# A change to a kernel

A Trainium2 kernel in raw Bass. Each change is traced through the code before it is run; then its result is given, and at the end why.

## The inputs

From the reference program:

~~~python
D_MODEL = 1024
BATCH = 1
SEQ = 512
DEPTH = 1
DEC_BATCH = 8
DEC_SEQ = 1
PAST_LEN = 4096
PAGE_SIZE = 128
HEAD_DIM = 64
W_MIX = D_MODEL
W_ATT = W_MIX // 2
W_MLSTM = W_MIX - W_ATT
H_ATT = W_ATT // HEAD_DIM
H_MLSTM = W_MLSTM // HEAD_DIM
DILATIONS = ((128, 1), (512, 4), (2048, 16))
MAX_WINDOW = 2048
ATT_BLOCK = 128
ROPE_THETA = 10000.0
CONV_W = 4
MLSTM_CHUNK = 64
PEER_HEADS = 8
PEER_NKEYS = 128
PEER_EXPERTS = PEER_NKEYS * PEER_NKEYS
PEER_DKEY = 256
PEER_TOPK = 16
PEER_BLOCK = 256
PROJ_SIZES = (W_ATT, W_ATT, W_ATT, 2 * W_MLSTM, W_MLSTM, 2 * H_MLSTM, W_MLSTM)
PROJ = sum(PROJ_SIZES)
EPS = 1e-6
NEG = -1e30
kernel_name = 'hymba_dilated_mlstm_peer_step'
_drawn_inputs = setup_inputs
def setup_inputs(seed: int = 0) -> dict:
    key = jax.random.key(seed)
    ks = jax.random.split(key, 24)
    f32 = jnp.float32
    def nrm(k, shape, scale):
        return scale * jax.random.normal(k, shape, f32)
    wb = min(MAX_WINDOW, PAST_LEN)
    forget_bias = jnp.linspace(3.0, 6.0, H_MLSTM, dtype=f32)
    b_gates = jnp.concatenate([nrm(ks[8], (DEPTH, H_MLSTM), 0.1),
                               forget_bias[None, :] + nrm(ks[9], (DEPTH, H_MLSTM), 0.1)], axis=-1)
    return {
        'x_prompt': nrm(ks[0], (BATCH, SEQ, D_MODEL), 1.0),
        'x_sample': nrm(ks[1], (DEC_BATCH, DEC_SEQ, D_MODEL), 1.0),
        'cache_attn_k': nrm(ks[2], (DEPTH, DEC_BATCH, wb, H_ATT, HEAD_DIM), 1.0),
        'cache_attn_v': nrm(ks[3], (DEPTH, DEC_BATCH, wb, H_ATT, HEAD_DIM), 1.0),
        'state_mlstm_C': nrm(ks[4], (DEPTH, DEC_BATCH, H_MLSTM, HEAD_DIM, HEAD_DIM), 0.1),
        'state_mlstm_n': nrm(ks[5], (DEPTH, DEC_BATCH, H_MLSTM, HEAD_DIM), 0.1),
        'state_mlstm_m': nrm(ks[6], (DEPTH, DEC_BATCH, H_MLSTM), 0.5),
        'state_mlstm_conv': nrm(ks[7], (DEPTH, DEC_BATCH, CONV_W - 1, 2 * W_MLSTM), 1.0),
        'norm1_g': 1.0 + nrm(ks[10], (DEPTH, D_MODEL), 0.02),
        'w_in': nrm(ks[11], (DEPTH, D_MODEL, PROJ), D_MODEL ** -0.5),
        'att_qnorm_g': 1.0 + nrm(ks[12], (DEPTH, HEAD_DIM), 0.02),
        'att_knorm_g': 1.0 + nrm(ks[13], (DEPTH, HEAD_DIM), 0.02),
        'b_gates': b_gates,
        'mlstm_conv_w': nrm(ks[14], (DEPTH, CONV_W, 2 * W_MLSTM), CONV_W ** -0.5),
        'mlstm_conv_b': nrm(ks[15], (DEPTH, 2 * W_MLSTM), 0.02),
        'mlstm_norm_g': 1.0 + nrm(ks[16], (DEPTH, W_MLSTM), 0.02),
        'w_out': nrm(ks[17], (DEPTH, W_MIX, D_MODEL), W_MIX ** -0.5),
        'norm2_g': 1.0 + nrm(ks[18], (DEPTH, D_MODEL), 0.02),
        'peer_w_query': nrm(ks[19], (DEPTH, D_MODEL, PEER_HEADS * PEER_DKEY), D_MODEL ** -0.5),
        'peer_qnorm_g': 1.0 + nrm(ks[20], (DEPTH, PEER_DKEY), 0.02),
        'peer_subkeys': nrm(ks[21], (DEPTH, PEER_HEADS, 2, PEER_NKEYS, PEER_DKEY // 2), (PEER_DKEY // 2) ** -0.5),
        'peer_u': nrm(ks[22], (DEPTH, PEER_EXPERTS, D_MODEL), D_MODEL ** -0.5),
        'peer_v': nrm(ks[23], (DEPTH, PEER_EXPERTS, D_MODEL), PEER_HEADS ** -0.5),
    }
def setup_inputs(seed=0):
    import zlib
    import numpy as np
    out = dict(_drawn_inputs(seed))
    spreads = {}
    factors = {'att_qnorm_g': 7.507,
     'att_knorm_g': 2.824,
     'mlstm_norm_g': 2.905,
     'norm2_g': 3.147,
     'peer_qnorm_g': 3.573}
    for name, (base, spread) in spreads.items():
        noise = np.random.default_rng([zlib.crc32(name.encode()), seed]).standard_normal(out[name].shape)
        drawn = base * np.exp(spread * noise) if base else spread * noise
        out[name] = jnp.asarray(drawn.astype(out[name].dtype))
    for name, factor in factors.items():
        out[name] = (out[name] * factor).astype(out[name].dtype)
    return out
~~~

## The kernel

This version passes the check below. Parts that the changes do not touch are left out, as marked.

~~~python
import math
import concourse.bass as bass
from concourse import mybir
F32 = mybir.dt.float32
BF16 = mybir.dt.bfloat16
U32 = mybir.dt.uint32
ALU = mybir.AluOpType
ACT = mybir.ActivationFunctionType
AX = mybir.AxisListType
P = 128
D = 1024
KT = D // P
SEQ = 512
DB = 8
NT = SEQ + DB
HALF = NT // 2
NPT = SEQ // P
NTT = NPT + 1
H = 8
DH = 64
WID = H * DH
# ... lines 22 to 32 left out
GATED = SEQ - P
# ... lines 34 to 65 left out
AT_V = 111
AT_PREPARE = 116
def gate_pairs_at(n):
    return [pair for pair in (2 * (n - AT_GATES), 2 * (n - AT_GATES) + 1) if 0 <= pair < NPAIRS]
# ... lines 70 to 76 stand in the diff
WGROUPS = ["mqk0", "mqk1", "q", "k", "v", "mv", "mo", "wo0", "wo1", "wq0", "wq1", "wq2", "wq3"]
def rows(i):
    return P if i < NPT else DB
def queries_before(h):
# ... lines 81 to 87 stand in the diff
    u = [("n1", f) for f in range(2)]
    u += [("gg",)]
    u += [("mqk", c, f) for c in range(8) for f in range(2)] + [("rt",)]
    u += [("q", i) for i in range(NPT)] + [("qk8",)] + [(g, i) for g in ("k", "v") for i in range(NPT)]
    u += [("vm8",), ("sq",), ("sk",)]
# ... lines 93 to 95 left out
    u += [("mo", 0), ("sS",), ("mo", 1), ("sP",), ("mo", 2), ("mo", 3), ("S", *att[0]), ("S", *att[1])]
    for n in range(0, len(att), 2):
        u += [("S", *at) for at in att[n + 2:n + 4]] + [("PT", *at) for at in att[n:n + 2]]
# ... lines 99 to 117 left out
def trunk_and_peer(nc, I, O):
# ... lines 119 to 122 left out
    pa = nc.alloc_psum_tensor("psum", [P, 8, 512], F32)
# ... lines 124 to 141 left out
    def emptied(eng, key):
        n = place[key]
        eng.wait_ge(free[n % RING], n // RING + 1)
# ... lines 145 to 156 left out
    tables = put("tables", [P, 4, GATED], BF16, c0)
# ... lines 158 to 172 left out
    PTs = put("PTs", [P, 192], F32, c0 + 6912)
    dP = put("dP", [64, H], F32, c0 + 7680)
    Pd = put("Pd", [DB, H], F32, c0 + 7712)
    k0 = c0 + 4 * NT * 4
    const = put("const", [P, C_END], F32, k0)
    par = put("par", [P, P_END], F32, k0 + C_END * 4)
# ... lines 179 to 188 left out
    causal = const[:, C_CAUSAL:C_CAUSAL + P]
# ... lines 190 to 197 left out
    qrow = [put(f"qrow{b}", [P, WID], F32, hs0 + 8192 + 2048 * b) for b in range(3)]
    nM = [put(f"nM{h}", [P, SEQ], F32, B0 + 8320 + 2048 * h if h < 4 else hs0 + 2048 * (h - 4)) for h in range(H)]
# ... lines 200 to 217 left out
    dtok = put("dtok", [DB, WID], F32, C0 + 14336)
    ktok = put("ktok", [P, NPT, WID], F32, E0 + 10240)
    dm = [put(f"dm{b}", [P, NPT, P], F32, at) for b, at in enumerate((C0 + 10240, E0 + 18432))]
    F0 = E0 + 20480
    zv = put("zv", [P, NTT, WID], F32, F0)
    Cst = put("Cst", [DH + 1, H, DH], F32, F0 + 4096)
    sgo = put("sgo", [P, NTT, WID], F32, F0 + 10240)
# ... lines 225 to 315 left out
    gbank = [pa[:, 4 + b, :] for b in range(4)]
    ybank = [pa[:, m, :] for m in range(KT)]
    d_qk = nc.dram_tensor("d_qk", (2, DB, WID), F32).ap()
    d_v = nc.dram_tensor("d_v", (DB, WID), F32).ap()
    d_q = nc.dram_tensor("d_q", (DB, WID), F32).ap()
    d_n = nc.dram_tensor("d_n", (H, SEQ), F32).ap()
# ... lines 322 to 335 left out
    dve, act_o, pool_o = sems("dve_order act_order pool_order")
# ... lines 337 to 339 left out
    rope_done, new_done, kp_out, vp_out, m_out = sems("rope_done new_done kp_out vp_out m_out")
    att_exp, att_inv, att_pv, att_out = sems(
        "att_exp att_inverse att_pv att_out")
    ml_diag, ml_exp, ml_wk, ml_norm = sems("ml_diag ml_exp ml_wk ml_norm")
    q_in = [sem(f"query_row_in{b}") for b in range(3)]
    n_in = [sem(f"row_maxima_in{half}") for half in range(2)]
# ... lines 346 to 348 left out
    k_used, s_neg, s_exp, s_prob, v_weighted, v_used = sems(
        "k_used s_neg s_exp s_prob v_weighted v_used")
# ... lines 351 to 353 left out
    g_sub, g_exp, tb_done, tb_high = sems("g_sub g_exp tb_done tb_high")
    qz_zero, s_used, rank_steps, one_hot, looked = sems("qz_zero scores_used rank_steps one_hot_ranks looked_up")
    tb_made, tb_read, gl_one, gl_L, gl_mm, gl_ev = sems(
        "tb_made tb_read gl_one gl_L gl_mm gl_ev")
# ... lines 358 to 360 left out
    uhi_done, ulo_done, vhi_done, vlo_done = sems("uhi_done ulo_done vhi_done vlo_done")
# ... lines 362 to 365 left out
    t_weighed, t_added = sems("tile_weighed tile_added")
    gu_in, w_stored = ([sem(f"{n}{b}") for b in range(2)] for n in ("gates_up_in", "w_stored"))
    ww_in = [sem(f"w_in_again{b}") for b in range(WRING)]
# ... lines 369 to 375 stand in the diff
        def __init__(self, eng, order):
            self.eng, self.order, self.count = eng, order, {}
        def __call__(self, ins, signal=None):
# ... lines 379 to 382 left out
        def release(self, ins, key):
            release(ins, key)
            emptied(self.eng, key)
    ATT = [(i, h) for i in range(NPT) for h in range(H)]
    UNITS = [(h, i, P) for h in range(H) for i in range(NPT)] + [(H, NPT, DB * H)]
    TILE = [(P, H * TOPK)] * NPT + [(DB * H, TOPK)]
    LASTS = {"mqk0": ("mqk", 3, 1), "mqk1": ("mqk", 7, 1), "wo0": ("wo", 3, 1), "wo1": ("wo", 7, 1)}
    LASTS.update(q=("qk8",), k=("k", NPT - 1), v=("vm8",), mv=("mv", NPT - 1), mo=("mo", NPT - 1))
# ... lines 391 to 393 left out
    def cache_arrived(eng, m):
        loads = sum(cache_slot(n) == cache_slot(m) for n in range(m + 1))
        eng.wait_ge(kv_in[cache_slot(m)], 48 * loads)
        return kv[cache_slot(m)]
# ... lines 398 to 402 left out
    with nc.allow_non_contiguous_dma(reason="a few hundred small elements of the decode batch"), block as blk:
        @blk.sync
        def _(sp):
            for k in range(0, KT, 2):
                sp.dma_start(xT[:, k:k + 2, :], I["xT"][:, k:k + 2, :]).then_inc(x_in[k // 2], 16)
                if k == 0:
                    sp.dma_start(par[:, :], I["par"]).then_inc(par_in, 16)
# ... lines 410 to 429 left out
            def load_query(b):
                sp.dma_start(qrow[b % 3][:, :], d_q[b].partition_broadcast(P)).then_inc(q_in[b % 3], 16)
# ... lines 432 to 456 left out
            sp.wait_ge(n_in[0], 64)
# ... lines 458 to 461 left out
            def load_u(g):
                if g >= 2:
                    sp.wait_ge(ulo_done, 4 * (g - 1))
# ... lines 465 to 511 left out
            for n in range(NKEYS):
# ... lines 513 to 539 left out
                if n == NKEYS - GC - 2:
                    sp.wait_ge(ulo_done, 4 * (NG - 1))
# ... lines 542 to 554 left out
        def _(pool):
# ... lines 556 to 558 left out
            for c in range(8):
                for f in range(2):
                    emptied(pool, ("mqk", c, f))
# ... lines 562 to 572 left out
            pool.dma_start(d_n, nrow[:, 0:SEQ]).then_inc(scr_g, 16)
# ... lines 574 to 576 left out
            emptied(pool, ("sq",))
            emptied(pool, ("sk",))
            for t in range(2):
                pool.dma_start(d_qk[t], qks[t][:, :]).then_inc(scr_qk, 16)
            emptied(pool, ("vm8",))
# ... lines 582 to 598 left out
            for key in [("v", i) for i in range(NPT)] + [("vm8",)]:
                emptied(pool, key)
            pool.wait_ge(k_used, DB)
            for i in range(NPT):
                pool.dma_start(O["vp"][i], zv[:, i, :]).then_inc(vp_out, 16)
            pool.dma_start(O["vs"], zv[0:DB, NPT, :]).then_inc(vp_out, 16)
            pool.wait_ge(rope_done, 2 * NTT)
# ... lines 606 to 621 stand in the diff
            pool.dma_start(O["np"], Cst[DH:DH + 1, :, :]).then_inc(Cp_out, 16)
# ... lines 623 to 629 stand in the diff
            pool.memset(qss[:, :], 0.0)
            pool.memset(qz[:, :, :, :], 0.0)
            pool.memset(qzsq[:, :, :, :], 0.0).then_inc(qz_zero, 1)
            for s, v in ((m_out, 16), (vp_out, VP_OUT), (kp_out, KP_OUT), (Cp_out, CP_OUT), (ms_out, MS_OUT)):
                pool.wait_ge(s, v)
            for u, (h, i, r) in enumerate(UNITS):
                P4 = lambda x: x.then_inc(pool_o, 1)
                pool.wait_ge(one_hot, u + 1)
                P4(pool.tensor_copy(ixf[0:r, :, :], ixs[u % 4][0:r, :, :]))
                pool.wait_ge(pool_o, SQUARES + 5 * u + 1)
                P4(pool.tensor_tensor(picked[0:r], eq[u % 2][0:r], ixf[0:r, :, :].unsqueeze(3).to_broadcast(
                    [r, 2, TOPK, TOPK]), ALU.mult))
                for n, (src, dst) in enumerate(((picked, fold8), (fold8, fold4), (fold4, fold2))):
                    w = 8 >> n
                    pool.wait_ge(pool_o, SQUARES + 5 * u + 2 + n)
                    P4(pool.tensor_tensor(dst[0:r], src[0:r, :, 0:w, :], src[0:r, :, w:2 * w, :], ALU.add))
                pool.wait_ge(pool_o, SQUARES + 5 * u + 5)
                pool.tensor_tensor(idx[0:r, i, :, (h % H) * TOPK:(h % H + 1) * TOPK], fold2[0:r, :, 0, :],
                                   fold2[0:r, :, 1, :], ALU.add).then_inc(looked, 1)
                pool.wait_ge(looked, u + 1)
# ... lines 650 to 684 left out
        def _(act):
# ... lines 686 to 689 left out
            for k in range(KT):
                act.wait_ge(x_in[k // 2], 16)
                A(hT[:, k, :], xT[:, k, :], ACT.Copy, scale=par[:, P_G1 + k:P_G1 + k + 1]).then_inc(h_done, 1)
# ... lines 693 to 710 left out
            emptied(act, ("rt",))
            for i in range(NPT):
                bk = arrived(act, ("v", i))
                release(A(zv[:, i, :], bk[:, :], ACT.Copy, scale=token_rms[:, i:i + 1]), ("v", i))
# ... lines 715 to 718 left out
            def output_gate(i):
                bk = arrived(act, ("mo", i))
                release(A(sgo[0:rows(i), i, :], bk[0:rows(i), :], ACT.Sigmoid, scale=token_rms[0:rows(i), i:i + 1]),
                        ("mo", i))
            bk = arrived(act, ("vm8",))
            A(zv[0:DB, NPT, :], bk[0:DB, :], ACT.Copy, scale=token_rms[0:DB, NPT:NTT])
            release(A(mv1[0:DB, NPT, :, 0:DH], bk[COLT:COLT + DB, :].rearrange("p (h d) -> p h d", h=H), ACT.Copy,
                      scale=token_rms[0:DB, NPT:NTT]), ("vm8",))
# ... lines 727 to 748 left out
            def attended(i):
                act.wait_ge(att_pv, H // 2 * (i + 1))
                if i == 0:
                    act.wait_ge(v_used, NPT)
                A(mixA[:, :, i * P:(i + 1) * P], acc[i % 2][:, :].rearrange("p (c t) -> p c t", c=4), ACT.Copy
# ... lines 754 to 760 stand in the diff
                        emptied(act, ("ST", h - 2, k))
                if 0 in parts:
                    for j in range(NPT - 1):
# ... lines 764 to 769 stand in the diff
                    ins.then_inc(ml_exp, 1)
            for n, (i, h) in enumerate(ATT):
                if n in DECAYED:
                    decay(*DECAYED[n])
                emptied(act, ("S", i, h))
                if n >= 3:
                    arrived(act, ("PT", *ATT[n - 3]))
# ... lines 777 to 781 left out
                if n - 2 in TURNED:
                    key = TURNED[n - 2]
                    bk = arrived(act, key)
                    if key[0] == "kt":
                        if key[1] == 0:
                            act.wait_ge(kp_out, KP_OUT)
                        copy(key, ktok[:, key[1], :], bk[:, :])
                    elif key[0] == "aT":
# ... lines 790 to 794 left out
            emptied(act, ("aT",))
            act.wait_ge(att_out, NPT)
            def keys_decayed(h):
                b = h % 2
                act.wait_ge(ml_exp, h + 1)
                if h >= 2:
                    arrived(act, ("NC", h - 2))
                for j in range(NPT):
                    last = OJ[j] + (NPT - j) * P - 1
                    now = decays(h)[:, last:last + 1]
                    if h == 0:
                        emptied(act, ("kt", j))
                    A(wk[b][:, j, :], ktok[:, j, h * DH:(h + 1) * DH], ACT.Copy, scale=now).then_inc(ml_wk, 1)
            keys_decayed(0)
            for h in range(H):
# ... lines 810 to 813 left out
                if h == 3:
                    act.wait_ge(v_used, DB)
                    A(sgo[0:DB, NPT, :], dacc[3 * COLT:3 * COLT + DB, :], ACT.Sigmoid, scale=token_rms[0:DB, NPT:NTT]
                      ).then_inc(act_o, 1)
            for i in range(NTT):
                r = rows(i)
# ... lines 820 to 822 left out
            def queries(h, a):
                if h >= 2:
                    arrived(act, ("sc", h - 2, NPT - 1))
                m, gain = 2 * h + a, par[:, P_GQN + a:P_GQN + a + 1]
# ... lines 827 to 833 left out
            def scores_out(u):
                h, i, r = UNITS[u]
# ... lines 836 to 842 left out
            def u_high(g):
# ... lines 844 to 846 left out
                for s in range(4):
                    A(u_hi[g % 2][:, 2 * s:2 * s + 2, :], u_raw[g % 2][:, 2 * s:2 * s + 2, :], ACT.Copy
                      ).then_inc(uhi_done, 1)
# ... lines 850 to 860 left out
            def evacuate(q):
# ... lines 862 to 866 left out
                A(stage[n % 2][:, :, at:at + 4], gbank[q % 4].rearrange("p (t e) -> p e t", t=4), ACT.Copy
# ... lines 868 to 923 left out
            act.wait_ge(ulo_done, 4 * NG)
# ... lines 925 to 927 left out
        def _(v):
# ... lines 929 to 981 left out
            for j in range(CW - 1):
                do(tt(convt[:, :, j, :], cst[:, :, j, :],
                      par[:, P_CW:P_CW + 32].rearrange("p (c w) -> p c w", w=4)[:, :, j:j + 1].to_broadcast([P, KT, DB]),
                      ALU.mult))
            for c in range(KT):
                for f in range(2):
                    bk = arrived(v, ("mqk", c, f))
                    t = slice(f * HALF, (f + 1) * HALF)
# ... lines 990 to 992 left out
                w = lambda j: par[:, P_CW + 4 * c + j:P_CW + 4 * c + j + 1]
                do(ts(qkT[:, c, :], mqkT[:, c, :], w(3), par[:, P_CB + c:P_CB + c + 1], ALU.mult, ALU.add))
# ... lines 995 to 1000 left out
            def rope(z, i, gain):
                r = rows(i)
# ... lines 1003 to 1007 left out
                do(tt(z3, z3, ss.unsqueeze(2).to_broadcast([r, H, DH]), ALU.mult))
                do(tt(z3, z3, par[0:r, gain:gain + DH].unsqueeze(1).to_broadcast([r, H, DH]), ALU.mult))
                cos = cosT[0:r, i, :].unsqueeze(1).to_broadcast([r, H, 32])
                sin = sinT[0:r, i, :].unsqueeze(1).to_broadcast([r, H, 32])
# ... lines 1012 to 1015 left out
                do(tt(z3[:, :, 0:32], t3[:, :, 0:32], u3[:, :, 0:32], ALU.subtract))
# ... lines 1017 to 1023 left out
            for g, z, gain in (("q", zq, P_GQ), ("k", zk, P_GK)):
                for i in range(NTT):
                    emptied(v, (g, i) if i < NPT else ("qk8",))
                    head_stat(z[0:rows(i), i, :], rt, i)
                for i in range(NTT):
                    heads = nv[0:rows(i), i * H:(i + 1) * H]
                    do(ts(heads, heads, 1.0 / DH, token_eps1[0:rows(i), i:i + 1], ALU.mult, ALU.add))
# ... lines 1031 to 1041 left out
            for b in range(DB):
                v.wait_ge(q_in[b % 3], 16 * (b // 3 + 1))
                keys = cache_arrived(v, b)
                do(tt(kprod[:, :, :], keys[:, :, :], qrow[b % 3][:, :].unsqueeze(1).to_broadcast([P, 3, WID]), ALU.mult))
# ... lines 1046 to 1051 left out
            n0 = par[:, P_N0:P_N0 + DH]
            do(tt(col(162), col(161), par[:, P_M0:P_M0 + 1], ALU.add))
            do(tt(col(320), col(162), col(160), ALU.max))
            do(tt(col(163), col(162), col(320), ALU.subtract))
            do(tt(col(164), col(160), col(320), ALU.subtract))
            do(ts(col(165), col(320), -1.0, None, ALU.mult), ms_ready)
            scale, gain, floor = col(166), col(167), col(168)
            bc_k = lambda x: x.unsqueeze(1).to_broadcast([P, 32, DH])
# ... lines 1060 to 1085 left out
            do(tt(Ct[:, :, :], v_.unsqueeze(2).to_broadcast([P, 32, DH]), bc_k(k_), ALU.mult))
            bk = arrived(v, ("sP",))
            do(v.tensor_copy(PTs[:, :], bk[:, 0:192]))
            do.release(v.tensor_copy(Pd[:, :], bk[0:DB, 192:192 + H]), ("sP",))
            do(stt(Cs[:, :, :], Ct[:, :, :], gain, Cs[:, :, :], ALU.mult, ALU.add), ms_made)
            def weigh_values(b):
                values = cache_arrived(v, DB + b)[:, :, :].rearrange("p g (h d) -> p g h d", h=H)
                probs = PTs[:, :].rearrange("p (g b h) -> p g b h", g=3, b=DB)[:, :, b, :]
# ... lines 1094 to 1099 stand in the diff
                i, h = ATT[n]
                w = (i + 1) * P
                bk = arrived(v, ("S", i, h))
                if n >= 3:
                    v.wait_ge(att_exp, n - 2)
                release(v.tensor_tensor_reduce(Sb[n % 3][:, 0:w], bk[:, 0:w], negmask[:, 384 - i * P:SEQ], 1.0, 3e38,
                                               ALU.add, ALU.min, st[:, 312 + n % 3:313 + n % 3]), ("S", i, h))
            def inverse_sum(n):
                v.wait_ge(att_exp, n + 1)
                v.reciprocal(st[:, 36 + n % 4:37 + n % 4], st[:, 20 + n % 16:21 + n % 16]).then_inc(att_inv, 1)
            def inverse_diagonal(n):
                v.wait_ge(att_inv, 2 * n + 1)
# ... lines 1112 to 1123 stand in the diff
            inverse_diagonal(0)
            for n, (i, h) in enumerate(ATT):
                if n + 1 < len(ATT):
                    inverse_sum(n + 1)
                if n + 2 < len(ATT):
                    row_max(n + 2)
                if n + 1 < len(ATT):
                    inverse_diagonal(n + 1)
                w = (i + 1) * P
                bk = arrived(v, ("PT", i, h))
                if n >= 3:
# ... lines 1135 to 1158 stand in the diff
                    v.wait_ge(ml_exp, h + x + 1)
                    if h >= 2:
                        arrived(v, ("NC", h + x - 2))
# ... lines 1162 to 1169 left out
            def add_attention_out(m, fs=range(2)):
                for f in fs:
                    t = slice(f * HALF, (f + 1) * HALF)
# ... lines 1173 to 1175 left out
            def head_out(h):
# ... lines 1177 to 1185 left out
                    v.wait_ge(ml_wk, 2 * NPT)
                hh = hraw[:, 0:NPT, h * DH:(h + 1) * DH]
                do.release(tt(hh, num[:, :, 0:DH], den.unsqueeze(2).to_broadcast([P, NPT, DH]), ALU.mult), ("NC", h))
# ... lines 1189 to 1202 stand in the diff
                if h == 2:
                    v.wait_ge(h4_in, 16)
                    head_stat(hraw[0:DB, NPT, :], ht, NPT)
                if h == 4:
                    v.wait_ge(act_o, 2)
                    do(tt(sgo[0:DB, NPT, :], sgo[0:DB, NPT, :], par[0:DB, P_GM:P_GM + WID], ALU.mult))
# ... lines 1209 to 1212 left out
            for i in range(NTT):
                r = rows(i)
                h3 = hraw[0:r, i, :].rearrange("p (h d) -> p h d", h=H)
                ins = tt(h3, h3, ny[0:r, i * H:(i + 1) * H].unsqueeze(2).to_broadcast([r, H, DH]), ALU.mult)
                if i < NPT:
                    ins.then_inc(ml_norm, 1)
                else:
                    do(ins)
                    tt(hraw[0:r, i, :], hraw[0:r, i, :], sgo[0:r, i, :], ALU.mult).then_inc(ml_norm, 1)
            add_attention_out(KT - 1)
            for m in range(KT):
                for f in range(2):
                    t = slice(f * HALF, (f + 1) * HALF)
# ... lines 1226 to 1229 left out
                ts(hT[:, m, :], xT[:, m, :], par[:, P_G2 + m:P_G2 + m + 1], None, ALU.mult).then_inc(h2_done, 1)
# ... lines 1231 to 1235 left out
            do(v.tensor_copy(msq8[:, :, :], msq2[0:1, SEQ:NT].unsqueeze(2).to_broadcast([1, DB, H])), ms_rows)
# ... lines 1237 to 1239 left out
            for ks in (range(0, 4), range(4, KT)):
                for k in ks:
                    if k >= 4:
                        v.wait_ge(hs_done, k - 3)
                    stt(hn[k % 4][:, :], xT[:, k, :], par[:, P_G2 + k:P_G2 + k + 1], rstd2[:, :], ALU.mult, ALU.mult
# ... lines 1245 to 1248 left out
                for k in ks:
                    v.wait_ge(hhi_done, k + 1)
                    tt(h_lo[:, k, :], hn[k % 4][:, :], h_hi[:, k, :], ALU.subtract).then_inc(hs_done, 1)
# ... lines 1252 to 1258 left out
            do(v.tensor_copy(ranks16[:, :, :], iota[:, 0:TOPK].unsqueeze(2).to_broadcast([P, TOPK, TOPK])))
            def picks_of(tensor, u):
                h, i, r = UNITS[u]
                return tensor[0:r, i, (h % H) * TOPK:(h % H + 1) * TOPK]
            def first8(u, a):
                r = UNITS[u][2]
                step(("first", u, a), v.max(vals[u % 2][0:r, a, 0:8], Ssb[u % NSC][0:r, a, :]))
            def index8(u, a):
                r = UNITS[u][2]
# ... lines 1268 to 1270 left out
            def strike8(u, a):
                r = UNITS[u][2]
# ... lines 1273 to 1277 left out
            def second8(u, a):
                r = UNITS[u][2]
# ... lines 1280 to 1284 left out
            def index16(u, a):
                r = UNITS[u][2]
# ... lines 1287 to 1289 left out
            def sums(u):
                r = UNITS[u][2]
                after(("second", u, 1))
                step(("sums", u), tt(cand[0:r, :, :], vals[u % 2][0:r, 0, :].unsqueeze(2).to_broadcast([r, TOPK, TOPK]),
                                     vals[u % 2][0:r, 1, :].unsqueeze(1).to_broadcast([r, TOPK, TOPK]), ALU.add))
            def flat(u):
                return cand[0:UNITS[u][2], :, :].rearrange("p a b -> p (a b)")
# ... lines 1297 to 1299 left out
            def sum_strike8(u):
                after(("sum first", u))
                step(("sum rest", u), v.match_replace(crest[0:UNITS[u][2], :], picks_of(SC, u)[:, 0:8], flat(u), LOWEST))
            def sum_index8(u):
                step(("sum index", u), v.max_index(CI[u % 2][0:UNITS[u][2], 0:8], picks_of(SC, u)[:, 0:8], flat(u)))
            def sum_second8(u):
                after(("sum rest", u))
                step(("sum second", u), v.max(picks_of(SC, u)[:, 8:16], crest[0:UNITS[u][2], :]))
            def sum_index16(u):
                after(("sum second", u))
                step(("sum index2", u), v.max_index(CI[u % 2][0:UNITS[u][2], 8:16], picks_of(SC, u)[:, 8:16],
                                                    crest[0:UNITS[u][2], :]))
            def rank_halves(u):
                r = UNITS[u][2]
# ... lines 1314 to 1316 left out
            def rank_copy(u):
                r = UNITS[u][2]
                after(("rank2", u))
                step(("ranks", u), v.tensor_copy(abf[0:r, :, :], abu[0:r, :, :]))
            def rank_rows(u):
                r = UNITS[u][2]
                after(("ranks", u))
                if u >= 2:
                    v.wait_ge(looked, u - 1)
                tt(eq[u % 2][0:r, :, :, :], abf[0:r, :, :].unsqueeze(2).to_broadcast([r, 2, TOPK, TOPK]),
                   ranks16[0:r, :, :].unsqueeze(1).to_broadcast([r, 2, TOPK, TOPK]), ALU.is_equal).then_inc(one_hot, 1)
            def u_low(g, s):
                v.wait_ge(uhi_done, g * 4 + s + 1)
                tt(u_lo[g % 2][:, 2 * s:2 * s + 2, :], u_raw[g % 2][:, 2 * s:2 * s + 2, :],
                   u_hi[g % 2][:, 2 * s:2 * s + 2, :], ALU.subtract).then_inc(ulo_done, 1)
            for u in range(len(UNITS) + 2):
                a, c, d = u < len(UNITS), 0 <= u - 1 < len(UNITS), 0 <= u - 2
                if a:
                    emptied(v, ("sc", *UNITS[u][0:2]))
                    if u >= 4:
                        v.wait_ge(looked, u - 3)
# ... lines 1338 to 1369 left out
                if u in U_LOW_AT:
                    g, s = U_LOW_AT[u]
                    u_low(g, s)
                    u_low(g, s + 1)
            emptied(v, ("mt",))
# ... lines 1375 to 1384 left out
            def per_head(stat, i):
                r, n = TILE[i]
                return stat[0:r, i * H:i * H + n // TOPK].unsqueeze(2).to_broadcast([r, n // TOPK, TOPK])
            for i in range(NTT):
                sc3 = by_head(SC, i)
                step(("lessmax", i), tt(by_head(gt, i), sc3, sc3[:, :, 0:1].to_broadcast([TILE[i][0], TILE[i][1] // TOPK, TOPK]),
                                        ALU.subtract))
# ... lines 1392 to 1404 left out
            for i in range(NTT):
                after(("share", i))
                ins = tt(by_head(gt, i), by_head(gt, i), per_head(nv, i), ALU.mult)
                if i < NPT - 1:
                    ins.then_inc(tb_done, 1)
                else:
# ... lines 1411 to 1425 stand in the diff
            first, second = idx[:, NPT - 1, 0, :], idx[:, NPT - 1, 1, :]
            sdo(v.tensor_copy(t_gate[:, XSLOTS:TSLOTS], gt[:, NPT - 1, :]))
            sdo(v.tensor_tensor_reduce(t_tmp[:, 1, :], ident, iota, 1.0, float(EXTRA), ALU.mult, ALU.add, t_who[:, :]))
            sdo(ts(t_tmp[:, 0, :], second, float(KEPT), t_who[:, :], ALU.mult, ALU.add))
            sdo(stt(t_arow[:, XSLOTS:TSLOTS], first, float(KEPT * P), t_tmp[:, 0, :], ALU.mult, ALU.add))
# ... lines 1431 to 1437 left out
            tail = slice(P - COLT, P)
# ... lines 1439 to 1462 left out
            sdo(stt(s_tmp[:, 0, :], s_tmp[:, 0, :], float(P * GC), s_tmp[:, 1, :], ALU.mult, ALU.add))
            sdo(stt(s_vrow, second, float(GC), s_tmp[:, 0, :], ALU.mult, ALU.add))
            sdo(v.tensor_copy(seld2[0:n64, :], seld))
# ... lines 1466 to 1471 stand in the diff
            keys = keys2[:, :, :].unsqueeze(1).to_broadcast([P, 4, P, 2])
            def gate_rows(u):
                each = lambda row: tables[:, row, 8 * u:8 * u + 8].rearrange(
                    "p (q t) -> p q t", q=4).unsqueeze(2).to_broadcast([P, 4, P, 2])
# ... lines 1476 to 1483 left out
            def v_low(g, s):
# ... lines 1485 to 1487 left out
                tt(v_lo[g % 2][:, s, :], v_raw[g % 2][:, s, :], v_hi[g % 2][:, s, :], ALU.subtract).then_inc(vlo_done, 1)
# ... lines 1489 to 1498 left out
            def w_low_up(i):
                g, c = EARLY + i // GC, i % GC
                v.wait_ge(whi_done, i + 1)
                tt(w_up[g % 2][:, 1, c, :], w_f[i % 2][:, :], w_up[g % 2][:, 0, c, :], ALU.subtract).then_inc(wlo_done, 1)
# ... lines 1503 to 1507 left out
            def early_rest(e):
                v.wait_ge(act_o, 2 + e + 1)
                tt(w_early[e % 3][:, 1, :, :], a_early[e % 2][:, :, :], w_early[e % 3][:, 0, :, :], ALU.subtract
# ... lines 1511 to 1565 left out
        def _(pe):
# ... lines 1567 to 1576 left out
            halves = [slice(0, HALF), slice(HALF, NT)]
# ... lines 1578 to 1642 left out
            token_tile("mo", 0)
# ... lines 1644 to 1648 left out
            token_tile("mo", 1)
# ... lines 1650 to 1654 left out
            def decode_values(b):
                pe.wait_ge(v_weighted, b + 1)
# ... lines 1657 to 1663 left out
            token_tile("mo", 2)
# ... lines 1665 to 1674 left out
            def values(n):
# ... lines 1676 to 1709 left out
            for n, (i, h) in enumerate(ATT):
# ... lines 1711 to 1719 left out
                if n % 2 == 0 and n >= 2:
                    values(n - 2)
                if n - 1 in TURNED:
                    turned(TURNED[n - 1])
            values(len(ATT) - 2)
            def decay_scores(h, ks):
                for k, js in ((k, js) for k, js in enumerate(((0,), (1, 3), (2,))) if k in ks):
                    bks = [claim(pe, ("ST", h + x, k)) for x in range(2)]
                    for j in js:
                        w, at = (NPT - j) * P, 3 * P if j == 3 else 0
                        for x in range(2):
                            ps = slice(64 * x, 64 * x + 64)
# ... lines 1732 to 1743 left out
            def numerators(h):
                b = h % 2
                bk = claim(pe, ("NC", h))
                for k in range(3):
                    emptied(pe, ("ST", h, k))
                if h == 0:
                    for i in range(NPT):
                        emptied(pe, ("mv", i))
# ... lines 1752 to 1758 left out
            emptied(pe, ("mA",))
# ... lines 1760 to 1775 left out
            for i in range(NTT):
                r = rows(i)
# ... lines 1778 to 1782 left out
            for i in range(NTT):
                emptied(pe, ("mM", i))
# ... lines 1785 to 1798 left out
            for h in range(H):
                for g, a in queries_before(h):
                    query(g, a)
                    if (g, a) == (0, 0):
                        for f in range(2):
                            bk = claim(pe, ("n2", f))
                            if f == 0:
                                pe.wait_ge(pool_o, SQUARES)
# ... lines 1807 to 1813 left out
                for m in (2 * h, 2 * h + 1):
                    for f in range(2):
                        emptied(pe, ("wq", m, f))
# ... lines 1817 to 1823 left out
                for i in range(NPT):
                    t = slice(i * P, (i + 1) * P)
# ... lines 1826 to 1830 left out
            for a in range(2):
                product(bk[0:64, a * P:(a + 1) * P], [(qz[:, a, h, :], skT[:, 2 * h + a, :]) for h in range(H)])
            product(bk[0:64, 256:257], [(qzsq[:, a, h, :], ones[:, 0:1]) for a in range(2) for h in range(H)],
# ... lines 1834 to 1845 stand in the diff
                mm.then_inc(a_made, 1)
            def transposed_tables():
                pe.wait_ge(looked, len(UNITS))
                for i in range(NPT - 1):
                    pe.wait_ge(tb_done, i + 1)
                    for x, src in enumerate((idx[:, i, 0, :], idx[:, i, 1, :], gt[:, i, :])):
                        mm = turn(gbank[i][:, x * P:(x + 1) * P], src, P)
                    mm.then_inc(tb_made, 1)
            def gates(q):
# ... lines 1855 to 1859 left out
                for t in range(4):
                    for part in range(2):
                        pair = 2 * (q % 2) + t // 2
                        mm = pe.matmul(gbank[q % 4][:, t * P:(t + 1) * P], oneR[u % PRING][:, pair, :, t % 2],
                                       gateL[u % PRING][:, part, pair, :, t % 2], start=(part == 0), stop=(part == 1))
                mm.then_inc(gl_mm, 1)
            for i in range(NPT - 3, NPT):
                emptied(pe, ("sc", H - 1, i))
            emptied(pe, ("sc", H, NPT))
# ... lines 1869 to 1925 left out
def kernel(x_prompt, x_sample, cache_attn_k, cache_attn_v, state_mlstm_C, state_mlstm_n, state_mlstm_m,
# ... lines 1927 to 1938 left out
    at = dict(q=0, k=WID, v=2 * WID, mqk0=3 * WID, mqk1=4 * WID, mv=5 * WID, mo=6 * WID + 16)
# ... lines 1940 to 1949 left out
    par = np.zeros((P, P_END), np.float32)
    par[:, P_G1:P_G1 + 8] = np.asarray(norm1_g)[0].reshape(KT, P).T
    par[:, P_G2:P_G2 + 8] = np.asarray(norm2_g)[0].reshape(KT, P).T
    par[:, P_GQN:P_GQN + 2] = np.asarray(peer_qnorm_g)[0].reshape(2, P).T
    par[:, P_CW:P_CW + 32] = np.asarray(mlstm_conv_w)[0].reshape(CW, KT, P).transpose(2, 1, 0).reshape(P, 32)
    par[:, P_CB:P_CB + 8] = np.asarray(mlstm_conv_b)[0].reshape(KT, P).T
    par[:, P_GQ:P_GQ + DH] = np.asarray(att_qnorm_g)[0]
    par[:, P_GK:P_GK + DH] = np.asarray(att_knorm_g)[0]
    par[:, P_GM:P_GM + WID] = np.asarray(mlstm_norm_g)[0]
    par[0:H, P_BG8:P_BG8 + 2] = np.asarray(b_gates)[0].reshape(2, H).T
    par[:, P_M0] = np.repeat(np.asarray(state_mlstm_m)[0].reshape(-1), 2)
# ... lines 1961 to 1981 left out
    I = {n: nc.dram_tensor(f"in_{n}", a.shape, mb.dt.from_np(a.dtype), kind="ExternalInput").ap() for n, a in ins.items()}
# ... lines 1983 to 1996 left out
~~~

## The check

Each version is built for the chip and then run in the instruction-level simulator with its race detector on. The run must end, and the outputs must be finite and agree with the reference within bounds. A version can fail by a data race, a semaphore race, a deadlock, NaN or inf, wrong values, a read of memory that it has not written, or a refusal by the build. The simulator fills memory that was never written with NaN and refuses most reads of bytes that still belong to an earlier tile.

## Change 1, to the kernel above

~~~diff
--- before.py
+++ after.py
@@ -70,7 +70,8 @@
 def early_at(n, lag):
     e = n - AT_EARLY - lag
     return e // GC if e >= 0 and e % GC == 0 and e // GC < EARLY else None
-U_LOW_AT = {17: (0, 0), 18: (0, 2), 22: (1, 0), 23: (1, 2), 25: (2, 0), 26: (2, 2), 29: (3, 0), 30: (3, 2), 33: (4, 0), 34: (4, 2)}
+RANKED = 5
+U_LOW_AT = {17: (0, 0), 18: (0, 2), 22: (1, 0), 23: (1, 2), 25: (2, 0), 26: (2, 2), 27: (3, 0), 28: (3, 2), 33: (4, 0), 34: (4, 2)}
 C_IDENT, C_IOTA, C_MASK, C_CAUSAL, C_COS, C_SIN, C_SEL, C_SELH, C_COL, C_END = 0, 128, 256, 768, 896, 1056, 1216, 1224, 1232, 1296
 P_G1, P_G2, P_GQN, P_CW, P_CB, P_GQ, P_GK, P_GM, P_BG8, P_M0, P_N0, P_END = (
     0, 8, 16, 18, 50, 58, 122, 186, 698, 700, 701, 768)
@@ -81,7 +82,7 @@
     if h == 0:
         return [(0, 0), (0, 1)]
     return ([(1, 0)] if h == 1 else []) + [(h, 1)] + ([(h + 1, 0)] if h + 1 < H else [])
-DIAGONAL, DECAYED = {26: 0, 27: 1}, {28: (0, [0]), 29: (0, [1]), 30: (1, [0]), 31: (1, [1])}
+DECAYED = {28: (0, [0]), 29: (0, [1]), 30: (1, [0]), 31: (1, [1])}
 DECODED = {1: 2, 4: 3, 13: 4, 16: 5, 19: 6, 22: 7}
 TURNED = {8: ("kt", 0), 12: ("kt", 1), 16: ("kt", 2), 20: ("kt", 3), 24: ("aT",), 28: ("mA",)}
 def psum_plan():
@@ -369,7 +370,8 @@
     t_row_in = [sem(f"tile_row_in{b}") for b in range(TROWS)]
     t_dots_in = [sem(f"tile_dots_in{b}") for b in range(DOTS)]
     y_out = sem("y_out")
-    SQUARES = KT - 1
+    GAINS = NPT
+    SQUARES = GAINS + KT - 1
     MOVED = (2 + HALVES * H) * 16
     CONV_OUT, KP_OUT, VP_OUT, MS_OUT, CP_OUT, SML_IN = 3 * 16, (NPT + 1) * 16, (NPT + 1) * 16, 3 * 16, 2 * 16, 9 * 16
     class Ordered:
@@ -606,16 +608,42 @@
             for i in range(NPT):
                 pool.dma_start(O["kp"][i], zk[:, i, :]).then_inc(kp_out, 16)
             pool.dma_start(O["ks"], zk[0:DB, NPT, :]).then_inc(kp_out, 16)
+            emptied(pool, ("sP",))
+            pool.wait_ge(v_weighted, 4)
+            for b in range(4, DB):
+                values = cache_arrived(pool, DB + b)[:, :, :].rearrange("p g (h d) -> p g h d", h=H)
+                probs = PTs[:, :].rearrange("p (g b h) -> p g b h", g=3, b=DB)[:, :, b, :]
+                pool.tensor_tensor(values, values, probs.unsqueeze(3).to_broadcast([P, 3, H, DH]), ALU.mult
+                                   ).then_inc(v_weighted, 1)
+            for i in range(GAINS):
+                emptied(pool, ("mo", i))
+                pool.tensor_tensor(sgo[:, i, :], sgo[:, i, :], par[:, P_GM:P_GM + WID], ALU.mult).then_inc(pool_o, 1)
+            def load_maxima(h):
+                pool.dma_start(nM[h][:, :], d_n[h].partition_broadcast(P)).then_inc(n_in[h // 4], 16)
+            def diagonal(h):
+                pool.wait_ge(n_in[h // 4], 64)
+                if h >= 2:
+                    pool.wait_ge(ml_exp, h - 1)
+                pool.tensor_tensor(dm[h % 2][:, :, :], nM[h][:, :].rearrange("p (j t) -> p j t", j=NPT),
+                                   causal.unsqueeze(1).to_broadcast([P, NPT, P]), ALU.add).then_inc(ml_diag, 1)
             pool.wait_ge(par_in, 32)
             pool.wait_ge(v_used, DB)
-            for h in range(H):
-                if h == 4:
-                    emptied(pool, ("S", *ATT[-1]))
-                pool.dma_start(nM[h][:, :], d_n[h].partition_broadcast(P)).then_inc(n_in[h // 4], 16)
+            for h in range(4):
+                load_maxima(h)
+            pool.wait_ge(kp_out, KP_OUT)
+            diagonal(0)
+            diagonal(1)
+            emptied(pool, ("S", *ATT[-1]))
+            for h in range(4, H):
+                load_maxima(h)
+            diagonal(2)
+            diagonal(3)
             pool.wait_ge(ml_wk, 2 * NPT)
             for k in range(3):
                 emptied(pool, ("ST", 1, k))
             pool.dma_start(hraw[0:DB, NPT, :], d_h.rearrange("(b x) v -> b x v", b=DB)).then_inc(h4_in, 16)
+            for h in range(4, H):
+                diagonal(h)
             for h in range(H):
                 emptied(pool, ("NC", h))
             pool.dma_start(O["Cp"].rearrange("h v k -> v h k"), Cst[0:DH, :, :]).then_inc(Cp_out, 16)
@@ -623,7 +651,7 @@
             for m in range(1, KT):
                 pool.wait_ge(sq2_done, m + 1)
                 if m > 1:
-                    pool.wait_ge(pool_o, m - 1)
+                    pool.wait_ge(pool_o, GAINS + m - 1)
                 pool.tensor_tensor(sq2sum[:, :], sq2sum[:, :] if m > 1 else sq2T[:, 0, :], sq2T[:, m, :], ALU.add
                                    ).then_inc(pool_o, 1)
             arrived(pool, ("wo", 7, 1))
@@ -754,7 +782,7 @@
                   ).then_inc(att_out, 1)
             def decay(h, parts=range(2)):
                 act.wait_ge(n_in[h // 4], 64)
-                act.wait_ge(ml_diag, h + 1)
+                emptied(act, ("aT",))
                 if h >= 4:
                     act.wait_ge(ml_wk, NPT * (h - 1))
                     for k in range(3):
@@ -764,6 +792,7 @@
                         A(decays(h)[:, OJ[j] + P:OJ[j] + (NPT - j) * P], nM[h][:, (j + 1) * P:SEQ], ACT.Exp,
                           bias=st[:, 48 + j * H + h:49 + j * H + h])
                 if 1 in parts:
+                    act.wait_ge(ml_diag, h + 1)
                     for j in range(NPT):
                         ins = A(decays(h)[:, OJ[j]:OJ[j] + P], dm[h % 2][:, j, :], ACT.Exp,
                                 bias=st[:, 48 + j * H + h:49 + j * H + h])
@@ -1094,6 +1123,9 @@
                 tt(values, values, probs.unsqueeze(3).to_broadcast([P, 3, H, DH]), ALU.mult).then_inc(v_weighted, 1)
             for b in range(4):
                 weigh_values(b)
+            emptied(v, ("vm8",))
+            do(tt(dtok[:, :].rearrange("p (h d) -> p h d", h=H), zv[0:DB, NPT, :].rearrange("p (h d) -> p h d", h=H),
+                  Pd[:, :].unsqueeze(2).to_broadcast([DB, H, DH]), ALU.mult))
             v.wait_ge(ms_out, MS_OUT)
             do(ts(negmask[:, :], maskt, -1.0, None, ALU.mult))
             def row_max(n):
@@ -1112,12 +1144,6 @@
                 if n >= 4:
                     arrived(v, ("PT", *ATT[n - 4]))
                 ts(inv_sum[n % 4][:, :], ident, st[:, 36 + n % 4:37 + n % 4], None, ALU.mult).then_inc(att_inv, 1)
-            def diagonal(h):
-                v.wait_ge(n_in[h // 4], 64)
-                if h >= 2:
-                    v.wait_ge(ml_exp, h - 1)
-                do(tt(dm[h % 2][:, :, :], nM[h][:, :].rearrange("p (j t) -> p j t", j=NPT),
-                      causal.unsqueeze(1).to_broadcast([P, NPT, P]), ALU.add), ml_diag)
             row_max(0)
             row_max(1)
             inverse_sum(0)
@@ -1135,24 +1161,11 @@
                     v.wait_ge(att_pv, (n - 3) // 2 + 1)
                 release(v.tensor_copy(PTb[n % 3][:, 0:i + 1, :], bk[:, 0:w].rearrange("p (j t) -> p j t", j=i + 1)),
                         ("PT", i, h))
-                if n % 3 == 0 and 4 <= n // 3 + 1 < DB:
-                    weigh_values(n // 3 + 1)
                 if n == 3 * DB + 1:
                     v.wait_ge(v_used, DB)
-                    new3 = zv[0:DB, NPT, :].rearrange("p (h d) -> p h d", h=H)
-                    do(tt(dtok[:, :].rearrange("p (h d) -> p h d", h=H), new3,
-                          Pd[:, :].unsqueeze(2).to_broadcast([DB, H, DH]), ALU.mult))
                     for g in range(3):
                         do(tt(dtok[:, :], dtok[:, :], dacc[COLT * g:COLT * g + DB, :], ALU.add),
                            new_done if g == 2 else None)
-                if n in DIAGONAL:
-                    if DIAGONAL[n] == 0:
-                        v.wait_ge(kp_out, KP_OUT)
-                    diagonal(DIAGONAL[n])
-                if i == 1 and h < NPT:
-                    emptied(v, ("mo", h))
-                    gate = sgo[0:rows(h), h, :]
-                    do(tt(gate, gate, par[0:rows(h), P_GM:P_GM + WID], ALU.mult))
             v.wait_ge(conv_out, CONV_OUT)
             def scores_decayed(h):
                 for x in range(2):
@@ -1189,14 +1202,14 @@
                 do(tt(ht[:, 0:NPT * DH].rearrange("p (i d) -> p i d", i=NPT), hh, hh, ALU.mult))
                 do(v.tensor_reduce(nv[:, h:NPT * H:H], ht[:, 0:NPT * DH].rearrange("p (i d) -> p i d", i=NPT),
                                    AX.X, ALU.add))
+                if h == 0:
+                    v.wait_ge(pool_o, GAINS)
                 do(tt(hh, hh, sgo[:, 0:NPT, h * DH:(h + 1) * DH], ALU.mult))
             for h in range(0, H, 2):
                 if h >= 2:
                     scores_decayed(h)
                     add_attention_out(h - 1)
                 if h + 2 < H:
-                    diagonal(h + 2)
-                    diagonal(h + 3)
                     add_attention_out(h)
                 head_out(h)
                 head_out(h + 1)
@@ -1411,15 +1424,6 @@
                     step("gathered gates", ins)
             for s in range(4):
                 u_low(6, s)
-            for i in range(NPT - 1):
-                t = slice(i * P, (i + 1) * P)
-                bk = gbank[i]
-                v.wait_ge(tb_made, i + 1)
-                v.tensor_copy(tables[:, 2, t], bk[:, 2 * P:3 * P]).then_inc(tb_high, 1)
-                v.tensor_copy(tables[:, 0, t], bk[:, 0:P])
-                v.tensor_copy(tables[:, 1, t], bk[:, P:2 * P])
-                v.wait_ge(tb_high, i + 1)
-                tt(tables[:, 3, t], bk[:, 2 * P:3 * P], tables[:, 2, t], ALU.subtract).then_inc(tb_read, 1)
             n64 = DB * H
             after("gathered gates")
             sdo = Ordered(v, s_steps)
@@ -1466,6 +1470,15 @@
             sdo(v.tensor_copy(t_gate[0:n64, 0:SSLOTS], s_gate[:, 0:SSLOTS]))
             sdo(v.tensor_copy(t_arow[0:n64, 0:SSLOTS], s_arow[:, 0:SSLOTS]))
             sdo(v.tensor_copy(t_vrow[0:n64, 0:SSLOTS], s_vrow[:, 0:SSLOTS]), s_rows_set)
+            for i in range(NPT - 1):
+                t = slice(i * P, (i + 1) * P)
+                bk = gbank[i]
+                v.wait_ge(tb_made, i + 1)
+                v.tensor_copy(tables[:, 2, t], bk[:, 2 * P:3 * P]).then_inc(tb_high, 1)
+                v.tensor_copy(tables[:, 0, t], bk[:, 0:P])
+                v.tensor_copy(tables[:, 1, t], bk[:, P:2 * P])
+                v.wait_ge(tb_high, i + 1)
+                tt(tables[:, 3, t], bk[:, 2 * P:3 * P], tables[:, 2, t], ALU.subtract).then_inc(tb_read, 1)
             v.wait_ge(tb_read, NPT - 1)
             v.wait_ge(hs_done, KT)
             do(v.tensor_copy(keys2[:, :, :], iota.unsqueeze(2).to_broadcast([P, P, 2])))
@@ -1834,12 +1847,14 @@
                     ("sc", H, NPT))
             def up(n):
                 g, c = n // GC, n % GC
-                if c == 0:
+                if c == 0 and g >= RANKED:
                     pe.wait_ge(ulo_done, g * 4 + 4)
                 if n >= 2:
                     pe.wait_ge(a_gelu, n - 1)
                 for k in range(KT):
                     for x, (w, hs) in enumerate(((u_hi, h_hi), (u_hi, h_lo), (u_lo, h_hi))):
+                        if c == 0 and g < RANKED and k % 2 == 0 and x != 1:
+                            pe.wait_ge(ulo_done if x else uhi_done, g * 4 + k // 2 + 1)
                         for f in range(2):
                             mm = pe.matmul(upair[n % 2][:, f, 0:HALF], w[g % 2][:, k, c * P:(c + 1) * P],
                                            hs[:, k, halves[f]], start=(k == 0 and x == 0), stop=(k == KT - 1 and x == 2))
~~~

### Trace

1. Hunks, in order.
   - `U_LOW_AT` moves group 3 from u=29,30 to u=27,28; `RANKED = 5` is new.
   - `DIAGONAL` goes.
   - `SQUARES` becomes `GAINS + KT - 1` = 11.
   - Pool gains value weighting for b=4..7 (`kv`, `PTs`, `v_weighted`), the four gate gains (`sgo`, `par`, `pool_o`), and all `diagonal(h)` (`nM`, `dm`, `ml_diag`). The `nM` loads are split in two.
   - The squares wait becomes `GAINS + m - 1`.
   - `decay` on Act waits `("aT",)` first, and `ml_diag` only for part 1.
   - On Vector the first `dtok` product moves ahead of `ms_out`; the weighting, diagonals and gains are removed; `head_out(0)` gets `v.wait_ge(pool_o, GAINS)`.
   - The `tables` copies move after the s-steps.
   - `up` waits per pair of k for groups below 5.

2. `v_weighted`: do two engines race on it? Vector does b=0..3, count 4. Pool waits `v_weighted, 4` and raises it to 5..8. PE waits `v_weighted, b + 1`. Values up to 4 come only from Vector, and 5..8 only from Pool in its own order, so no wait is met by the wrong increment.

3. Pool's reads there. `kv` is covered by `cache_arrived(pool, DB+b)`, the same 48-per-load wait that Vector had. `PTs` is written by `do(v.tensor_copy(PTs...))`, followed by `do.release(... ("sP",))`; `emptied(pool, ("sP",))` therefore covers it. The operands are SBUF fp32, [128,3,8,64] with a broadcast; nothing touches PSUM.

4. Can `PTs` be overwritten while Pool still reads it? `PTs` is at `c0 + 6912`, and the placement of `decays` is left out. `decay(0,[0])` runs at n=28 after `emptied(act, ("aT",))`. Act handles `aT` at n=26, since `TURNED[24]` is taken at n-2, so this wait is on an earlier Act release and cannot stick. PE issues the `aT` transpose at n=25, after its last `decode_values` at n=22, which takes `v_used` to 8; the transpose's own wait is not printed. `v_used` = 8 itself needs all Pool weighting done.

5. Gains: Pool reads `par` before its `pool.wait_ge(par_in, 32)`. Is `par` loaded? `emptied(pool, ("sP",))` and `v_weighted, 4` come from Vector after it read `par[:, P_M0...]` and the conv weights, and Act's `hT` uses `par` too. The load is ordered by these chains. `sgo[:, i, :]` is written by Act's `output_gate(i)`, whose release is the `("mo", i)` awaited. All four tiles have 128 rows; row NPT stays with Vector.

6. `pool_o` counts: gains 1..4; squares m=1 gives 5, m=2 waits 4+1=5, m=7 waits 10 and gives 11 = `SQUARES`. Unit u has `ixf`, `picked` and three folds, five increments, so `SQUARES + 5*u + 1` up to `+5` match. PE's `SQUARES` wait is 11. `head_out(0)` waits 4 before multiplying by `sgo`.

7. Diagonals. `dm[0]` and `dm[1]` are at `C0 + 10240` and `E0 + 18432`; `zk` is protected by `pool.wait_ge(kp_out, KP_OUT)`, kept from the Vector version. Vector's `ms_out` wait used to precede these writes: does Pool have it? `v_used, DB` needs PE's last `decode_values` at n=22, which follows PE work fed by Vector's `row_max` and `PTb`, all after `v.wait_ge(ms_out, MS_OUT)`. The order holds transitively. Reuse: `diagonal(2)` waits `ml_exp` 1, `diagonal(7)` waits 6, matching the `dm[h % 2]` reader.

8. Deadlock? Pool reaches `diagonal(0)` after n=22; Act needs `ml_diag` 1 at n=29 and 2 at n=31. Pool then waits for the release of the last S tile, loads 4..7, and does diagonals 2 and 3 on `ml_exp` 1 and 2. It next waits `ml_wk` 8 and the ST releases of head 1. Act's `keys_decayed(0)` and `(1)` need `ml_exp` 1 and 2, the first also the `kt` releases, which Act itself made earlier; `decay(2)` and `(3)` need `ml_diag` 3 and 4, already issued ahead of that wait. `decay(4)` waits `ml_wk` 12 in any case. No cycle appears.

9. `decay` part 0 without `ml_diag`: can it overwrite `decays` still being read? For h >= 4 it still waits `ml_wk, NPT*(h-1)` and the ST releases of h-2. For h=2,3 the buffers' placement is left out.

10. The early `dtok` product. It reads `zv[0:DB, NPT]`, ordered by `emptied(v, ("vm8",))` because Act writes `zv` before the releasing copy, and `Pd`, written above by Vector under `do.release`. It writes `C0 + 14336`, 2048 bytes, now before `v.wait_ge(ms_out, MS_OUT)`. Could those bytes belong to `Cs`, which an output DMA is still reading? The placements of `Cs` and `Ct` are left out, so this stays open. The later adds at n=25 still wait `v_used, DB`.

11. `up`: for g<5, c=0, k=0, x=0 waits `uhi_done` 4g+1 and x=2 waits `ulo_done` 4g+1; k=6 waits 4g+4. Each slice s covers k=2s and 2s+1, matching `u_low` and Act's copies. For c>0 the counts were already reached. `ulo_done` stays in group order: 26:(2,2), 27:(3,0), 28:(3,2), 33:(4,0).

12. Vector at u=27 waits `uhi_done` 13. `load_u(3)` needs `ulo_done` 8, reached at u=23, and the reuse of `u_hi[1]` needs group 1's products, which need nothing beyond u=23. Act's own ordering is left out; the printed lines give no cycle.

13. Moved `tables` copies: `tb_made`, `tb_high` and `tb_read` move together, and `v.wait_ge(tb_read, NPT - 1)` still follows. `gbank` i is held until `tb_read`. The s-scratch coexisted with live tables before, so the swap creates no new overlap.

14. Apart from `decay` part 0 for h=2,3, left open in step 9, the printed lines order every moved access except `dtok` against `Cs`, where the addresses are missing. If that overlap exists, it would be a data race. The riskiest access that closes is Pool's late `PTs` read, apparently closed by `emptied(act, ("aT",))`. A pass is the likelier forecast.

Verdict before the run: it passes the check (chance of passing: 70 in 100).

### Result

The version failed with a data race.

~~~text
RaceCondition: Single-core race (core 0)
READ(idx_208) without proper synchronization with prior op WRITE(idx_208) which is Pool instruction #268, but this READ is only synchronized with Pool instructions through #262.
Prior Instruction I-1469 :  PL TensorTensor wait:S[pool_order]>=171 out=[dt.float32@idx_208_set+880:[[1280, 128], [128, 2], [1, 16]]] in=[dt.float32@fold2_215_set:[[64, 128], [32, 2], [1, 16]], dt.float32@fold2_215_set+16:[[64, 128], [32, 2], [1, 16]]] op=AluOpType.add  update:S[looked_up]++1
Current Instruction I-7271 : DVE TensorScalarPtr wait:S[sample_steps]>=2 out=[dt.float32@t_tmp_203_set:[[256, 128], [1, 128]]] in=[dt.float32@idx_208_set+896:[[1280, 128], [1, 128]], 144, dt.float32@t_who_69_set:[[1, 128], [1, 1]]] op0=AluOpType.mult reverse0=False op1=AluOpType.add reverse1=False apply_transpose=False is_tensor_scalar_addr=False is_scalar_tensor_tensor=False is_tensor_tensor_scan=False negate_second_output=False  update:S[sample_steps]++1
~~~

## Trying a fix

Vector reads `second = idx[:, NPT - 1, 1, :]` (offset 896) without waiting for Pool's write at 880. That offset is 3*256 + 112: tile 3, head 7, so u=31; `pool_order` 171 = 11 + 5*31 + 5 agrees. Vector's last printed `looked` wait is `rank_rows(32)`, for 31, which counts only through u=30, matching #262. Formerly the `tables` copies stood first, and their `tb_made` wait carried PE's `pe.wait_ge(looked, len(UNITS))`. Moving those copies behind the s-steps removed that cover. Vector needs all 33 `looked` increments before `first, second`: 32 for this tile, the 33rd for u=32's decode slot, likely read by the later s-steps. A direct wait there also covers `t_arow`'s read of `first`, and leaves the copies moved, where waiting on `tb_made` would tie the s-steps to PE again.

~~~diff
--- before.py
+++ after.py
@@ -1428,4 +1428,5 @@
             after("gathered gates")
             sdo = Ordered(v, s_steps)
+            v.wait_ge(looked, len(UNITS))
             first, second = idx[:, NPT - 1, 0, :], idx[:, NPT - 1, 1, :]
             sdo(v.tensor_copy(t_gate[:, XSLOTS:TSLOTS], gt[:, NPT - 1, :]))
~~~

Pool raises `looked` once per unit, so 33 means that every `idx` write is done. All `one_hot` increments are issued by Vector earlier, so Pool can reach 33 and the wait cannot close a cycle. The remaining risk is that the lost `tb_made` wait also ordered s-step writes after PE or Act reads of bytes whose placement is left out; the wait on Pool would not cover those. The named race should go, and a pass is likely. Chance of passing: 77 in 100.

The patched version passed the check.

The run confirms that the `looked` wait supplies the missing order and that the feared second race did not show; the patched version was not run on a chip. The patch cures the fault and keeps the `tables` copies behind the s-steps. It gives up any overlap of the `t_gate` copy and the `t_who` step, which do not read `idx`, with Pool's last lookups. For the reads of `first` and `second` themselves a count of 32 would do; the 33rd increment is for a later reader on left-out lines, marked "likely". That the wait closes no cycle also rests on left-out lines, Vector's calls of `rank_rows` and what Pool does after `pool.wait_ge(looked, u + 1)`; for those the passing run is the evidence.

## Why change 1 failed

The rule comes from the code and the message: Vector may read `idx` only after a wait that covers Pool's last write of the tile it reads. Before the change the `tables` block ahead of the s-steps protected these lines through PE. For these reads of `idx` a direct wait is a full substitute, because `looked` is raised by the writing instruction itself.

The Trainium skill's architecture overview calls unsynchronised access by two engines a real hazard. A chip could read stale indices and form wrong rows; not run.

The trace in hindsight. Step 13 went wrong by what it left out. It says, truly, that "`tb_made`, `tb_high` and `tb_read` move together", and concludes from the placement of the bytes alone that "the swap creates no new overlap". It checked the moved block's own semaphores and banks, and the s-scratch against `tables`, and assumed that the code now running earlier needed nothing from that block.

The waits leaving that place were never listed against the next readers. The line `first, second = idx[:, NPT - 1, 0, :], idx[:, NPT - 1, 1, :]`, Pool's `.then_inc(looked, 1)` and PE's `pe.wait_ge(looked, len(UNITS))` are all printed.

Step 14 has the same gap: it judges the moved accesses, while the `idx` reads were not moved and lost their order all the same. Its suspicion of `dtok` against `Cs`, from step 10, is not what failed; the patched version keeps the early `dtok` product and passed. The recount of `SQUARES` in step 6 holds.

To carry over. When a block containing semaphore waits moves later on an engine, check what the instructions it now follows relied on from those waits, including orders passed on through another engine, as `tb_made` passed on `looked`.
